# Odd-layer attention: q, k and z projected directly in transposed (feature by token) layout, with per-head weight blocks and a broadcast row scale

A Trainium2 kernel in Tile, reviewed for correctness before it was run.

## The reference

~~~python
import math
import jax, jax.numpy as jnp
from jax import lax
import numpy as np
D_MODEL = 2048
BATCH = 1
SEQ = 256
DEPTH = 2
CHUNK = 64
N_LEFT_CHUNKS = 8
BAND = (N_LEFT_CHUNKS + 1) * CHUNK
A_HEADS = 16
A_HEAD_DIM = 64
A_WIDTH = A_HEADS * A_HEAD_DIM
MAX_REL = 128
N_REL = 2 * MAX_REL + 1
S5_WIDTH = D_MODEL // 2
S5_GROUP = 16
S5_GROUPS = S5_WIDTH // S5_GROUP
S5_STATE = 64
DT_MIN = 0.001
DT_MAX = 0.1
C_HEADS = 16
C_HEAD_DIM = 128
C_WIDTH = C_HEADS * C_HEAD_DIM
Q_BLOCK = 128
EVEN_MIX = A_WIDTH + S5_WIDTH
W_IN_EVEN = 3 * A_WIDTH + S5_WIDTH + A_WIDTH + S5_WIDTH
W_IN_ODD = 3 * C_WIDTH + C_WIDTH + C_HEADS
N_EVEN = (DEPTH + 1) // 2
N_ODD = DEPTH // 2
EPS = 1e-6
kernel_name = "hybrid_chunked_attn_s5_fox_encoder"
def rmsnorm(x, g):
    xf = x.astype(jnp.float32)
    y = xf * lax.rsqrt(jnp.mean(xf * xf, axis=-1, keepdims=True) + EPS)
    return (y * g.astype(jnp.float32)).astype(x.dtype)
def chunked_relpos_attention(q, k, v, rel_bias):
    b, l, h, dh = q.shape
    nc = l // CHUNK
    qc = q.reshape(b, nc, CHUNK, h, dh)
    pad = ((0, 0), (N_LEFT_CHUNKS, 0), (0, 0), (0, 0), (0, 0))
    kc = jnp.pad(k.reshape(b, nc, CHUNK, h, dh), pad)
    vc = jnp.pad(v.reshape(b, nc, CHUNK, h, dh), pad)
    band_idx = jnp.arange(nc)[:, None] + jnp.arange(N_LEFT_CHUNKS + 1)[None, :]
    kb = jnp.take(kc, band_idx, axis=1).reshape(b, nc, BAND, h, dh)
    vb = jnp.take(vc, band_idx, axis=1).reshape(b, nc, BAND, h, dh)
    scale = 1.0 / math.sqrt(dh)
    s = jnp.einsum('bcqhd,bckhd->bhcqk', qc, kb).astype(jnp.float32) * scale
    rel = jnp.arange(CHUNK)[:, None] + N_LEFT_CHUNKS * CHUNK - jnp.arange(BAND)[None, :]
    rel_idx = jnp.clip(rel, -MAX_REL, MAX_REL) + MAX_REL
    bias = rel_bias.astype(jnp.float32)[:, rel_idx]
    key_chunk = jnp.arange(nc)[:, None] - N_LEFT_CHUNKS + jnp.arange(BAND)[None, :] // CHUNK
    valid = key_chunk >= 0
    s = s + bias[None, :, None]
    s = jnp.where(valid[None, None, :, None, :], s, -jnp.inf)
    p = jax.nn.softmax(s, axis=-1).astype(v.dtype)
    o = jnp.einsum('bhcqk,bckhd->bcqhd', p, vb)
    return o.reshape(b, l, h * dh)
def s5_ssm(u, lam_re, lam_im, log_dt, b_re, b_im, c_re, c_im, d_skip):
    bsz, l, _ = u.shape
    uf = u.astype(jnp.float32).reshape(bsz, l, S5_GROUPS, S5_GROUP)
    lr = lam_re.astype(jnp.float32)
    li = lam_im.astype(jnp.float32)
    dt = jnp.exp(log_dt.astype(jnp.float32))[:, None]
    mag = jnp.exp(lr * dt)
    ang = li * dt
    a_re = mag * jnp.cos(ang)
    a_im = mag * jnp.sin(ang)
    den = lr * lr + li * li
    nr = a_re - 1.0
    ni = a_im
    coef_re = (nr * lr + ni * li) / den
    coef_im = (ni * lr - nr * li) / den
    br = b_re.astype(jnp.float32)
    bi = b_im.astype(jnp.float32)
    bb_re = coef_re[..., None] * br - coef_im[..., None] * bi
    bb_im = coef_re[..., None] * bi + coef_im[..., None] * br
    bu_re = jnp.einsum('blgc,gpc->blgp', uf, bb_re)
    bu_im = jnp.einsum('blgc,gpc->blgp', uf, bb_im)
    a_re_t = jnp.broadcast_to(a_re, (1, l, S5_GROUPS, S5_STATE))
    a_im_t = jnp.broadcast_to(a_im, (1, l, S5_GROUPS, S5_STATE))
    def combine(e1, e2):
        ar1, ai1, xr1, xi1 = e1
        ar2, ai2, xr2, xi2 = e2
        return (ar2 * ar1 - ai2 * ai1,
                ar2 * ai1 + ai2 * ar1,
                ar2 * xr1 - ai2 * xi1 + xr2,
                ar2 * xi1 + ai2 * xr1 + xi2)
    _, _, xr, xi = lax.associative_scan(combine, (a_re_t, a_im_t, bu_re, bu_im), axis=1)
    y = (jnp.einsum('blgp,gcp->blgc', xr, c_re.astype(jnp.float32))
         - jnp.einsum('blgp,gcp->blgc', xi, c_im.astype(jnp.float32))
         + d_skip.astype(jnp.float32) * uf)
    return y.reshape(bsz, l, S5_WIDTH)
def forgetting_attention(q, k, v, log_f):
    b, l, h, dh = q.shape
    nqb = l // Q_BLOCK
    cum = jnp.cumsum(log_f, axis=1).transpose(0, 2, 1)
    qb = q.reshape(b, nqb, Q_BLOCK, h, dh).transpose(1, 0, 3, 2, 4)
    cq = cum.reshape(b, h, nqb, Q_BLOCK).transpose(2, 0, 1, 3)
    kpos = jnp.arange(l)
    scale = 1.0 / math.sqrt(dh)
    def block(args):
        qi, cqi, bi = args
        s = jnp.einsum('bhqd,bkhd->bhqk', qi, k).astype(jnp.float32) * scale
        s = s + cqi[..., None] - cum[:, :, None, :]
        qpos = bi * Q_BLOCK + jnp.arange(Q_BLOCK)
        s = jnp.where(kpos[None, :] <= qpos[:, None], s, -jnp.inf)
        p = jax.nn.softmax(s, axis=-1).astype(v.dtype)
        return jnp.einsum('bhqk,bkhd->bqhd', p, v)
    o = lax.map(block, (qb, cq, jnp.arange(nqb)))
    return o.transpose(1, 0, 2, 3, 4).reshape(b, l, h * dh)
def even_layer(x, norm_g, w_in, rel_bias, lam_re, lam_im, log_dt, b_re, b_im,
               c_re, c_im, d_skip, w_glu, b_glu, w_out):
    bsz, l, _ = x.shape
    hn = rmsnorm(x, norm_g)
    proj = hn @ w_in
    cuts = [A_WIDTH, 2 * A_WIDTH, 3 * A_WIDTH, 3 * A_WIDTH + S5_WIDTH,
            4 * A_WIDTH + S5_WIDTH]
    q, k, v, u, z_a, z_b = jnp.split(proj, cuts, axis=-1)
    shp = (bsz, l, A_HEADS, A_HEAD_DIM)
    o_a = chunked_relpos_attention(q.reshape(shp), k.reshape(shp), v.reshape(shp), rel_bias)
    o_a = o_a * jax.nn.silu(z_a)
    y = jax.nn.gelu(s5_ssm(u, lam_re, lam_im, log_dt, b_re, b_im, c_re, c_im, d_skip).astype(x.dtype))
    o_b = y * jax.nn.sigmoid(y @ w_glu + b_glu)
    o_b = o_b * jax.nn.silu(z_b)
    return x + jnp.concatenate([o_a, o_b], axis=-1) @ w_out
def odd_layer(x, norm_g, w_in, b_forget, w_out):
    bsz, l, _ = x.shape
    hn = rmsnorm(x, norm_g)
    proj = hn @ w_in
    cuts = [C_WIDTH, 2 * C_WIDTH, 3 * C_WIDTH, 4 * C_WIDTH]
    q, k, v, z, f_logit = jnp.split(proj, cuts, axis=-1)
    log_f = jax.nn.log_sigmoid((f_logit + b_forget).astype(jnp.float32))
    shp = (bsz, l, C_HEADS, C_HEAD_DIM)
    o = forgetting_attention(q.reshape(shp), k.reshape(shp), v.reshape(shp), log_f)
    o = o * jax.nn.silu(z)
    return x + o @ w_out
def setup_inputs(seed: int = 0) -> dict:
    key = jax.random.key(seed)
    ks = jax.random.split(key, 20)
    f32 = jnp.float32
    x = jax.random.normal(ks[0], (BATCH, SEQ, D_MODEL), f32)
    norm_even_g = 1.0 + 0.05 * jax.random.normal(ks[1], (N_EVEN, D_MODEL), f32)
    w_in_even = jax.random.normal(ks[2], (N_EVEN, D_MODEL, W_IN_EVEN), f32) * D_MODEL ** -0.5
    rel_bias = 0.2 * jax.random.normal(ks[3], (N_EVEN, A_HEADS, N_REL), f32)
    n = jnp.arange(S5_STATE, dtype=f32)
    s5_lambda_re = -0.5 + 0.01 * jax.random.normal(ks[4], (N_EVEN, S5_GROUPS, S5_STATE), f32)
    s5_lambda_im = math.pi * n + 0.01 * jax.random.normal(ks[5], (N_EVEN, S5_GROUPS, S5_STATE), f32)
    s5_log_dt = jax.random.uniform(ks[6], (N_EVEN, S5_GROUPS), f32,
                                   math.log(DT_MIN), math.log(DT_MAX))
    s5_b_re = jax.random.normal(ks[7], (N_EVEN, S5_GROUPS, S5_STATE, S5_GROUP), f32) * (2 * S5_GROUP) ** -0.5
    s5_b_im = jax.random.normal(ks[8], (N_EVEN, S5_GROUPS, S5_STATE, S5_GROUP), f32) * (2 * S5_GROUP) ** -0.5
    s5_c_re = jax.random.normal(ks[9], (N_EVEN, S5_GROUPS, S5_GROUP, S5_STATE), f32) * (2 * S5_STATE) ** -0.5
    s5_c_im = jax.random.normal(ks[10], (N_EVEN, S5_GROUPS, S5_GROUP, S5_STATE), f32) * (2 * S5_STATE) ** -0.5
    s5_d = 0.5 * jax.random.normal(ks[11], (N_EVEN, S5_GROUPS, S5_GROUP), f32)
    w_glu = jax.random.normal(ks[12], (N_EVEN, S5_WIDTH, S5_WIDTH), f32) * S5_WIDTH ** -0.5
    b_glu = 0.02 * jax.random.normal(ks[13], (N_EVEN, S5_WIDTH), f32)
    w_out_even = jax.random.normal(ks[14], (N_EVEN, EVEN_MIX, D_MODEL), f32) * EVEN_MIX ** -0.5
    norm_odd_g = 1.0 + 0.05 * jax.random.normal(ks[15], (N_ODD, D_MODEL), f32)
    w_in_odd = jax.random.normal(ks[16], (N_ODD, D_MODEL, W_IN_ODD), f32) * D_MODEL ** -0.5
    b_forget = jax.random.uniform(ks[17], (N_ODD, C_HEADS), f32, 1.0, 4.0)
    w_out_odd = jax.random.normal(ks[18], (N_ODD, C_WIDTH, D_MODEL), f32) * C_WIDTH ** -0.5
    final_norm_g = 1.0 + 0.05 * jax.random.normal(ks[19], (D_MODEL,), f32)
    return {"x": x, "norm_even_g": norm_even_g, "w_in_even": w_in_even, "rel_bias": rel_bias,
            "s5_lambda_re": s5_lambda_re, "s5_lambda_im": s5_lambda_im, "s5_log_dt": s5_log_dt,
            "s5_b_re": s5_b_re, "s5_b_im": s5_b_im, "s5_c_re": s5_c_re, "s5_c_im": s5_c_im,
            "s5_d": s5_d, "w_glu": w_glu, "b_glu": b_glu, "w_out_even": w_out_even,
            "norm_odd_g": norm_odd_g, "w_in_odd": w_in_odd, "b_forget": b_forget,
            "w_out_odd": w_out_odd, "final_norm_g": final_norm_g}
def reference(x, norm_even_g, w_in_even, rel_bias, s5_lambda_re, s5_lambda_im, s5_log_dt,
              s5_b_re, s5_b_im, s5_c_re, s5_c_im, s5_d, w_glu, b_glu, w_out_even,
              norm_odd_g, w_in_odd, b_forget, w_out_odd, final_norm_g):
    for layer in range(DEPTH):
        i = layer // 2
        if layer % 2 == 0:
            x = even_layer(x, norm_even_g[i], w_in_even[i], rel_bias[i], s5_lambda_re[i],
                           s5_lambda_im[i], s5_log_dt[i], s5_b_re[i], s5_b_im[i], s5_c_re[i],
                           s5_c_im[i], s5_d[i], w_glu[i], b_glu[i], w_out_even[i])
        else:
            x = odd_layer(x, norm_odd_g[i], w_in_odd[i], b_forget[i], w_out_odd[i])
    return rmsnorm(x, final_norm_g)
_drawn_inputs = setup_inputs
def setup_inputs(seed=0):
    import zlib
    import numpy as np
    out = dict(_drawn_inputs(seed))
    spreads = {}
    factors = {'norm_even_g': 6.609,
     'rel_bias': 4.688,
     's5_lambda_re': 64.0,
     's5_lambda_im': 58.68,
     's5_log_dt': 59.672,
     's5_b_re': 64.0,
     's5_b_im': 64.0,
     's5_c_re': 64.0,
     's5_c_im': 64.0,
     'w_glu': 5.592,
     'b_glu': 64.0,
     'norm_odd_g': 2.805}
    for name, (base, spread) in spreads.items():
        noise = np.random.default_rng([zlib.crc32(name.encode()), seed]).standard_normal(out[name].shape)
        drawn = base * np.exp(spread * noise) if base else spread * noise
        out[name] = __import__('jax').numpy.asarray(drawn.astype(out[name].dtype))
    for name, factor in factors.items():
        out[name] = (out[name] * factor).astype(out[name].dtype)
    return out
~~~

## The kernel before

This version passed the check below.

Parts that the change does not touch are left out, as marked.

~~~python
import math
from contextlib import ExitStack
import concourse.bass as bass
import concourse.tile as tile
from concourse import mybir
from concourse._compat import with_exitstack
from concourse.masks import make_identity
F32 = mybir.dt.float32
F32R = mybir.dt.float32r
AF = mybir.ActivationFunctionType
ALU = mybir.AluOpType
AX = mybir.AxisListType
PSUM = bass.MemoryType.PSUM
DRAM = bass.MemoryType.DRAM
P = 128
L = 256
D = 2048
NT = 512
CK = 2
EPS = 1e-6
NEG = -1.0e30
LOWEST = -3.0e38
AH, AD = 16, 64
CH, CD = 16, 128
G, GC, PS5 = 64, 16, 64
TC, NCH = 8, 32
NGQ = 16
# ... lines 28 to 32 left out
MAGIC = 12582912.0
PI_F = 3.1415925
SPLIT_AHEAD = 3000
@with_exitstack
def trunk(ctx: ExitStack, tc: tile.TileContext, a, out: bass.AP):
    nc = tc.nc
    const = ctx.enter_context(tc.tile_pool(name="const", bufs=1))
    wp = ctx.enter_context(tc.tile_pool(name="wp", bufs=3))
    actp = ctx.enter_context(tc.tile_pool(name="actp", bufs=1))
    dram = ctx.enter_context(tc.tile_pool(name="dram", bufs=1, space=DRAM))
    ps_acc = ctx.enter_context(tc.tile_pool(name="ps_acc", bufs=3, space=PSUM))
    ps_tr = ctx.enter_context(tc.tile_pool(name="ps_tr", bufs=3, space=PSUM))
    ps_sc = ctx.enter_context(tc.tile_pool(name="ps_sc", bufs=2, space=PSUM))
    warm = const.tile([P, 1], F32, name="warm")
    nc.vector.memset(warm, 0.0)
    nc.scalar.activation(warm, warm, AF.Exp)
    gE = const.tile([P, 16], F32, name="gE")
    nc.sync.dma_start(gE, a["gE"])
    xin = a["x"].rearrange("(t p) d -> p t d", p=P)
    ident = const.tile([P, P], F32, name="ident")
    make_identity(nc, ident)
    gO = const.tile([P, 16], F32, name="gO")
    nc.gpsimd.dma_start(gO, a["gO"])
    mhalf = const.tile([P, 2], F32, name="mhalf")
    nc.gpsimd.memset(mhalf, -0.5)
    def rstd_of(parts, name, n=2):
        ms, r, c = (const.tile([P, n], F32, name=f"{w}_{name}") for w in ("ms", "rs", "rc"))
        nc.vector.tensor_reduce(ms, parts, axis=AX.X, op=ALU.add)
        nc.vector.tensor_scalar(ms, ms, 1.0 / D, EPS, op0=ALU.mult, op1=ALU.add)
        nc.gpsimd.tensor_tensor(r, ms, mhalf[:, 0:n], op=ALU.pow)
        nc.vector.tensor_tensor(c, r, r, op=ALU.mult)
        nc.vector.tensor_tensor(c, c, ms, op=ALU.mult)
        nc.vector.tensor_scalar(c, c, -0.5, 1.5, op0=ALU.mult, op1=ALU.add)
        nc.vector.tensor_tensor(r, r, c, op=ALU.mult)
        return r
    def vexp(pool, dst, src, n, key):
        V = nc.vector
        xc, kf, r, p_ = (pool.tile([P, n], F32, name=f"ve{i}_{key}", tag=f"ve{i}", bufs=1) for i in range(4))
        ki = pool.tile([P, n], mybir.dt.int32, name=f"vei_{key}", tag="vei", bufs=1)
        V.tensor_scalar(xc, src, 89.0, -90.0, op0=ALU.min, op1=ALU.max)
        V.tensor_scalar(kf, xc, 1.0 / math.log(2.0), MAGIC, op0=ALU.mult, op1=ALU.add)
        V.tensor_scalar(kf, kf, MAGIC, -127.0, op0=ALU.subtract, op1=ALU.max)
        V.scalar_tensor_tensor(r, kf, -LN2_1, xc, op0=ALU.mult, op1=ALU.add)
        V.scalar_tensor_tensor(r, kf, -LN2_2, r, op0=ALU.mult, op1=ALU.add)
        V.tensor_scalar(kf, kf, 127.0, None, op0=ALU.add)
        V.tensor_copy(ki, kf)
        V.tensor_scalar(ki, ki, 23, None, op0=ALU.logical_shift_left)
        V.tensor_scalar(p_, r, 1.0 / 5040.0, None, op0=ALU.mult)
        for c in (1.0 / 720.0, 1.0 / 120.0, 1.0 / 24.0, 1.0 / 6.0, 0.5, 1.0):
            V.scalar_tensor_tensor(p_, p_, c, r, op0=ALU.add, op1=ALU.mult)
        V.scalar_tensor_tensor(dst, p_, 1.0, ki.bitcast(F32), op0=ALU.add, op1=ALU.mult)
    def split_T(src, c, g, dh, dl, name):
        for half in range(2):
            pt = ps_tr.tile([P, 2, L], F32, name=f"pt_{name}_{c}_{half}", tag="tr")
            for kk in range(2):
                kb = c * 4 + half * 2 + kk
                for t in range(2):
                    nc.tensor.transpose(pt[:, kk, t * P:(t + 1) * P],
                                        src[:, t, kb * P:(kb + 1) * P], ident)
            for kk in range(2):
                kb = c * 4 + half * 2 + kk
                nc.scalar.activation(dh[:, kb, :], pt[:, kk, :], AF.Copy, scale=g[:, kb:kb + 1])
                nc.vector.scalar_tensor_tensor(dl[:, kb, :], pt[:, kk, :], g[:, kb:kb + 1],
                                               dh[:, kb, :].bitcast(F32), op0=ALU.mult, op1=ALU.subtract)
    wpos = [0]
    def next_w(split=None, dst=None):
        i = wpos[0]
        wpos[0] += 1
        raw = wp.tile([P, CK * NT], F32, name=f"wr_{i}", tag="wr", bufs=4)
        if dst:
            wh, wl = dst
        else:
            wh = wp.tile([P, CK * NT], F32R, name=f"wh_{i}", tag="wh", bufs=3)
            wl = wp.tile([P, CK * NT], F32R, name=f"wl_{i}", tag="wl", bufs=3)
        step = NT if split else CK * NT
        for o in range(0, CK * NT, step):
            c = slice(o, o + step)
            nc.sync.dma_start(raw[:, c], a["w"][i][:, c])
            if split:
                split(o // NT)
            with tc.high_priority(offset=SPLIT_AHEAD):
                nc.scalar.activation(wh[:, c], raw[:, c], AF.Copy)
                nc.vector.tensor_tensor(wl[:, c], raw[:, c], wh[:, c].bitcast(F32), op=ALU.subtract)
        return wh, wl
    def project(ah, al, nkb, name, ready=None, by_token=False):
        acc = [ps_acc.tile([P, NT], F32, name=f"acc_{name}_{t}", tag="acc") for t in range(2)]
        def block(kb, wh, wl, t):
            c = slice(kb % CK * NT, (kb % CK + 1) * NT)
            sh, sl = ah[:, kb, t * P:(t + 1) * P], al[:, kb, t * P:(t + 1) * P]
            nc.tensor.matmul(acc[t], sh, wh[:, c], start=kb == 0, stop=False)
            nc.tensor.matmul(acc[t], sh, wl[:, c], start=False, stop=False)
            nc.tensor.matmul(acc[t], sl, wh[:, c], start=False, stop=kb == nkb - 1)
        if by_token:
            for t in range(2):
                for kb in range(nkb):
                    block(kb, *ready[kb // CK], t)
        else:
            for kc in range(nkb // CK):
                wh, wl = ready[kc] if ready else next_w()
                for kb in range(kc * CK, (kc + 1) * CK):
                    for t in range(2):
                        block(kb, wh, wl, t)
        return acc
    xTh = actp.tile([P, 16, L], F32R, name="xTh", tag="ah")
    xTl = actp.tile([P, 16, L], F32R, name="xTl", tag="al")
    l0 = ctx.enter_context(ExitStack())
    l0p = l0.enter_context(tc.tile_pool(name="l0p", bufs=1))
    s5bx, s5ax = ExitStack(), ExitStack()
    s5b = s5bx.enter_context(tc.tile_pool(name="s5b", bufs=1, side="right", reuse_waits="tile"))
    s5 = s5ax.enter_context(tc.tile_pool(name="s5", bufs=1, side="right", reuse_waits="tile"))
    xt = s5b.tile([P, 2, D], F32, name="xt", tag="X")
    xr = [s5b.tile([P, 8, L], F32, name=f"xTr_{c}", tag=t_) for c, t_ in enumerate(("un", "uT"))]
    pre = []
    def x_block(kb):
        src = xr[kb // 8][:, kb % 8, :]
        nc.scalar.activation(xTh[:, kb, :], src, AF.Copy, scale=gE[:, kb:kb + 1])
        nc.vector.scalar_tensor_tensor(xTl[:, kb, :], src, gE[:, kb:kb + 1],
                                       xTh[:, kb, :].bitcast(F32), op0=ALU.mult, op1=ALU.subtract)
    for k0, k1 in ((0, 2), (2, 4), (4, 8), (8, 12), (12, 16)):
        nc.sync.dma_start(xr[k0 // 8][:, k0 % 8:k0 % 8 + k1 - k0, :], a["xT"][:, k0:k1, :])
        if k0 == 0:
            pre.append(next_w(split=x_block))
            continue
        for kb in range(k0, k1):
            x_block(kb)
        pre.append(next_w())
        if k0 != 2:
            pre.append(next_w())
    r0 = r0q = None
    def rms0(xt):
        parts = const.tile([P, 2, 1], F32, name="ssp0")
        for t in range(2):
            nc.scalar.activation(xt[:, t, :], xt[:, t, :], AF.Square, accum_out=parts[:, t, :])
        r = rstd_of(parts, "0")
        rq = const.tile([P, 2], F32, name="r0q")
        nc.vector.tensor_scalar(rq, r, 1.0 / math.sqrt(AD), None, op0=ALU.mult)
        return r, rq
    u_d = dram.tile([L, G * GC], F32, name="u_d")
    y_d = dram.tile([L, G * GC], F32, name="y_d")
    k_d = dram.tile([NGQ, P, 2 * TC * GC], F32, name="k_d")
    m_d = dram.tile([8, P, 8, TC * GC], F32, name="m_d")
    uts = []
    for n in range(2):
        if n == 1:
            pre = [next_w() for _ in range(3)]
            for t in range(2):
                tc.keep_in_program_order(nc.sync.dma_start(xt[:, t, :], xin[:, t, :]))
                pre += [next_w() for _ in range(2)]
            r0, r0q = rms0(xt)
            pre.append(next_w())
            for t in range(2):
                nc.vector.tensor_scalar(uts[t], uts[t], r0[:, t:t + 1], None, op0=ALU.mult)
                nc.sync.dma_start(u_d[t * P:(t + 1) * P, 0:NT], uts[t])
        acc = project(xTh, xTl, 16, f"u{n}", pre)
        for t in range(2):
            ut = s5b.tile([P, NT], F32, name=f"ut_{n}_{t}", tag="ut", bufs=3)
            uts.append(ut)
            if n == 0:
                nc.scalar.copy(ut, acc[t])
            else:
                nc.scalar.activation(ut, acc[t], AF.Copy, scale=r0[:, t:t + 1])
                nc.sync.dma_start(u_d[t * P:(t + 1) * P, NT:], ut)
        if n == 0:
            def sm(name):
                return s5.tile([P, G], F32, name=name, tag="sm_" + name)
            lr, li, dt = sm("lr"), sm("li"), sm("dt")
            for h in range(2):
                nc.gpsimd.dma_start(lr[h * 64:(h + 1) * 64, :], a["s5lr"])
                nc.gpsimd.dma_start(li[h * 64:(h + 1) * 64, :], a["s5li"])
            nc.gpsimd.dma_start(dt, a["s5dt"].to_broadcast([P, G]))
            dcol = s5.tile([P, NGQ], F32, name="dcol")
            nc.gpsimd.dma_start(dcol, a["s5d"])
            sgn = s5.tile([P, 1], F32, name="sgn")
            nc.vector.memset(sgn[0:64, :], -1.0)
            nc.vector.memset(sgn[64:128, :], 1.0)
            nsgn = s5.tile([P, 1], F32, name="nsgn")
            nc.vector.memset(nsgn[0:64, :], 1.0)
            nc.vector.memset(nsgn[64:128, :], -1.0)
            ddiag = s5.tile([P, NGQ, GC], F32, name="ddiag")
            dmask = s5.tile([P, GC], F32, name="dmask")
# ... lines 213 to 217 left out
            V = nc.vector
# ... lines 219 to 234 left out
            pr = s5.tile([P, 9, G], F32, name="pr")
            pi = s5.tile([P, 9, G], F32, name="pi")
# ... lines 237 to 240 left out
            tp = s5.tile([P, 4, G], F32, name="tp")
# ... lines 242 to 252 left out
            psg = s5.tile([P, 9, G], F32, name="psg")
            V.tensor_scalar(psg, pi, sgn, None, op0=ALU.mult)
            den, nr, cr, ci, cs, ncs = (s5.tile([P, G], F32, name=n_, tag="sm_" + t_) for n_, t_ in (
# ... lines 256 to 271 left out
            e2 = s5b.tile([P, 2, G], F32, name="e2")
            V.tensor_copy(e2[:, 0, :], psg[:, 8, :])
            V.tensor_scalar(e2[:, 1, :], psg[:, 8, :], -1.0, None, op0=ALU.mult)
            e1t = s5b.tile([P, G], F32, name="e1t")
            V.tensor_copy(e1t, pr[:, 8, :])
            m_in = []
            def tables(e):
                s0 = e * 8
                W = nc.gpsimd
                bc = s5.tile([P, 8, 4, GC], F32, name=f"bc_{e}", tag="bc", bufs=2)
                bd = nc.sync.dma_start(bc, a["s5bc"][:, s0:s0 + 8])
                if e == 0:
                    tc.keep_in_program_order(bd)
                def gb(t_):
                    return t_[:, s0:s0 + 8].unsqueeze(2).to_broadcast([P, 8, GC])
                bb = s5.tile([P, 8, 32], F32, name=f"bb_{e}", tag="bb", bufs=2)
                W.memset(bb, 0.0)
                bw = s5.tile([P, 8, GC], F32, name=f"bw_{e}", tag="bw", bufs=2)
                tt = s5.tile([P, 8, GC], F32, name=f"tt_{e}", tag="tt", bufs=1)
                cc = s5.tile([P, 2, 8, GC], F32, name=f"cc_{e}", tag="cc", bufs=2)
# ... lines 292 to 298 left out
                nc.scalar.activation(cc[:, 1], bc[:, :, 3, :], AF.Copy, scale=-1.0)
                def pw(t_, sl):
                    n_ = len(range(9)[sl])
                    return (t_[:, sl, s0:s0 + 8].rearrange("p l s -> p s l").unsqueeze(3)
                            .to_broadcast([P, 8, n_, GC]))
                w1 = s5.tile([P, 8, TC, GC], F32, name=f"w1_{e}", tag="w1", bufs=2)
                tw = s5.tile([P, 8, 9, GC], F32, name=f"tw_{e}", tag="tw", bufs=1)
# ... lines 306 to 311 left out
                mx = s5.tile([P, 8, 9, GC], F32, name=f"mx_{e}", tag="mx", bufs=2)
                tm = s5.tile([P, 8, 9, GC], F32, name=f"tm_{e}", tag="tm", bufs=1)
# ... lines 314 to 318 left out
                mi_ = s5b.tile([P, 8, P], F32, name=f"min_{e}", tag="min", bufs=4)
                for q in range(2):
                    pm = ps_tr.tile([P, 4, P], F32, name=f"pm_{e}_{q}", tag="tr")
# ... lines 322 to 325 left out
                pk = ps_sc.tile([P, 2, P], F32, name=f"pk_{e}", tag="sc")
# ... lines 327 to 332 left out
                ks = s5.tile([P, 2, 2 * P], F32, name=f"ks_{e}", tag="ks", bufs=1)
# ... lines 334 to 337 left out
            NE_EARLY = 3
            for e in range(NE_EARLY):
                tables(e)
    un = s5b.tile([P, TC, G * GC // 4], F32, name="un", tag="un")
# ... lines 342 to 344 left out
    uT = s5b.tile([P, NGQ, P], F32, name="uT")
    for b in range(4):
        un4 = s5b.tile([P, 4, TC, GC], F32, name=f"un4_{b}", tag="un4", bufs=1)
        nc.scalar.copy(un4, un[:, :, b * 64:(b + 1) * 64].rearrange("p j (k c) -> p k j c", c=GC))
        pu = ps_tr.tile([P, 4, P], F32, name=f"pu_{b}", tag="tr")
# ... lines 350 to 352 left out
    X = s5b.tile([P, 2, G, NCH + 1], F32, name="X")
    nc.gpsimd.memset(X[:, :, :, 0:1], 0.0)
    for e in range(8):
        if e >= NE_EARLY:
            tables(e)
        pv = ps_sc.tile([P, 2, P], F32, name=f"pv_{e}", tag="sc")
# ... lines 359 to 362 left out
        vs = s5b.tile([P, 2, 2, P], F32, name=f"vs_{e}", tag="vs", bufs=2)
# ... lines 364 to 366 left out
        pt = ps_tr.tile([P, 2, 2, P], F32, name=f"pvt_{e}", tag="tr")
# ... lines 368 to 375 left out
    st1 = s5b.tile([P, 2, G], F32, name="st1")
    st2 = s5b.tile([P, 2, G], F32, name="st2")
# ... lines 378 to 383 left out
    zb = l0p.tile([P, 2, 2 * NT], F32, name="zb")
    zaT = l0p.tile([P, 8, L], F32, name="zaT")
    def gate(z_, nm, n):
        acc = project(xTh, xTl, 16, f"{nm}{n}")
        for t in range(2):
            nc.scalar.activation(z_[:, t, n * NT:(n + 1) * NT], acc[t], AF.Silu, scale=r0[:, t:t + 1])
    gate(zb, "zb", 0)
    for n in range(2):
        acc = project(xTh, xTl, 16, f"za{n}")
        for t in range(2):
            zt = s5b.tile([P, NT], F32, name=f"za_{n}_{t}", tag="ut", bufs=3)
            nc.scalar.activation(zt, acc[t], AF.Silu, scale=r0[:, t:t + 1])
            pz = ps_tr.tile([P, 4, P], F32, name=f"pz_{n}_{t}", tag="tr")
# ... lines 397 to 399 left out
    at = l0.enter_context(tc.tile_pool(name="at", bufs=2, reuse_waits="tile"))
    yTh = at.tile([P, 8, L], F32R, name="yTh", bufs=1)
    yTl = at.tile([P, 8, L], F32R, name="yTl", bufs=1)
    def scores(qT, kT, rows, keys):
        pscs = [ps_sc.tile([P, 3, P], F32, name=f"psc_{key}", tag="sc") for key in keys]
# ... lines 405 to 409 left out
    def probs(pool, psc, bias0, bias1, key, scaled=False):
        lg = pool.tile([P, 3, P], F32, name=f"lg_{key}", tag="lg")
        mx_ = pool.tile([P, 2], F32, name=f"mx_{key}", tag="mxs", bufs=3)
# ... lines 413 to 416 left out
        nm = pool.tile([P, 2], F32, name=f"nm_{key}", tag="nms", bufs=3)
        nc.vector.tensor_scalar(nm, mx_, -1.0, None, op0=ALU.mult)
        sm_ = pool.tile([P, 2], F32, name=f"sm_{key}", tag="sms", bufs=3)
        nc.scalar.activation(lg[:, 0, :], lg[:, 0, :], AF.Exp, bias=nm[:, 0:1], accum_out=sm_[:, 0:1])
        nc.scalar.activation(lg[:, 1:3, :], lg[:, 1:3, :], AF.Exp, bias=nm[:, 1:2], accum_out=sm_[:, 1:2])
        rs = pool.tile([P, 2], F32, name=f"rs_{key}", tag="rss", bufs=10)
# ... lines 423 to 426 left out
        pp = ps_tr.tile([P, 3, P], F32, name=f"pp_{key}", tag="tr")
        for b in range(3):
            nc.tensor.transpose(pp[:, b, :], lg[:, b, :], ident)
        pT = pool.tile([P, 3, P], F32, name=f"pT_{key}", tag="pT", bufs=5)
        nc.vector.tensor_copy(pT, pp)
        return pT, rs
    def out_T(o_, w, dh, dl, kb, key):
        po = ps_tr.tile([P, L], F32, name=f"po_{key}", tag="tr")
# ... lines 435 to 438 left out
    def s5_final():
        yn = s5b.tile([P, TC, 256], F32, name="yn", tag="un")
        for e in range(8):
            tt_ = s5b.tile([P, 8, P], F32, name=f"T_{e}", tag="min", bufs=4)
# ... lines 443 to 447 left out
            mo = s5b.tile([P, 8, P], F32, name=f"mo_{e}", tag="min", bufs=4)
            nc.sync.dma_start(mo, m_d[e])
            py = ps_sc.tile([P, 2, TC, GC], F32, name=f"py_{e}", tag="sc")
# ... lines 451 to 465 left out
        for hh in range(2):
            for ih in range(2):
                py = ps_tr.tile([P, 4, P], F32, name=f"pyt_{hh}_{ih}", tag="tr")
                for k in range(4):
                    nc.tensor.transpose(py[:, k, :], yn[:, ih * 4 + k, hh * P:(hh + 1) * P], ident)
                src = py.rearrange("p i (g n) -> p g n i", n=NCH)
                def dst(t_):
                    return (t_.rearrange("p (g h) (n i) -> p h g n i", h=2, i=TC)
                            [:, hh, :, :, ih * 4:ih * 4 + 4])
# ... lines 475 to 477 left out
    for hf in range(2):
        q = at.tile([P, 2, NT], F32, name=f"q_{hf}", tag="qk")
# ... lines 480 to 482 left out
        k = at.tile([P, 2, NT], F32, name=f"k_{hf}", tag="qk")
# ... lines 484 to 487 left out
        for hp in range(4):
            pqk = ps_tr.tile([P, 2, L], F32, name=f"pqk_{hf}_{hp}", tag="tr")
            for w, src in ((0, q), (1, k)):
                for t in range(2):
                    nc.tensor.transpose(pqk[:, w, t * P:(t + 1) * P], src[:, t, hp * P:(hp + 1) * P], ident)
            qkT = at.tile([P, 2, L], F32, name=f"qkT_{hf}_{hp}", tag="qkT")
            nc.scalar.copy(qkT, pqk)
            bt = at.tile([P, 2, L], F32, name=f"bt_{hf}_{hp}", tag="bt")
            h0 = hf * 8 + hp * 2
            nc.sync.dma_start(bt, bass.AP(rbx.tensor, rbx.offset + h0 * 384, [[1, P], [384, 2], [1, L]]))
            nc.gpsimd.memset(bt[0:64, :, 0:64], NEG)
            pscs = scores(qkT[:, 0, :], qkT[:, 1, :], [slice(0, 64), slice(64, 128)], [f"a{h0}", f"a{h0 + 1}"])
            for hh in range(2):
                work.append(probs(at, pscs[hh], bt[:, hh, P - 1::-1], bt[:, hh, ::-1], f"a{h0 + hh}", scaled=True))
        if hf == 0:
            s5_final()
            s5bx.close()
            res = ctx.enter_context(tc.tile_pool(name="res", bufs=1, side="right", reuse_waits="tile"))
            x = res.tile([P, 2, D], F32, name="xr")
            catx = l0.enter_context(tc.tile_pool(name="catx", bufs=1, side="right", reuse_waits="tile"))
            cTh = catx.tile([P, 16, L], F32R, name="cTh")
            cTl = catx.tile([P, 16, L], F32R, name="cTl")
        v = at.tile([P, 2, NT], F32, name=f"v_{hf}", tag="v", bufs=1)
        acc = project(xTh, xTl, 16, f"v{hf}")
        for t in range(2):
            nc.scalar.activation(v[:, t, :], acc[t], AF.Copy, scale=r0[:, t:t + 1])
        for hp in range(4):
            kb = hf * 4 + hp
            po = ps_sc.tile([P, L], F32, name=f"poa_{hf}_{hp}", tag="sc")
            for b in range(2):
                for hh in range(2):
                    pT = work[hp * 2 + hh][0]
                    c = slice(hh * 64, hh * 64 + 64)
                    vc = slice(hp * P + hh * 64, hp * P + hh * 64 + 64)
                    if b == 0:
                        nc.tensor.matmul(po[c, :], v[:, 0, vc], pT[:, 0:2, :], start=True, stop=False,
                                         tile_position=(0, hh * 64))
                    else:
                        nc.tensor.matmul(po[c, P:L], v[:, 1, vc], pT[:, 2, :], start=False, stop=True,
                                         tile_position=(0, hh * 64))
            og = at.tile([P, L], F32, name=f"og_{hf}_{hp}", tag="og", bufs=4)
            nc.vector.tensor_tensor(og, po, zaT[:, kb, :], op=ALU.mult)
            nc.scalar.copy(cTh[:, kb, :], og)
            nc.vector.tensor_tensor(cTl[:, kb, :], og, cTh[:, kb, :].bitcast(F32), op=ALU.subtract)
    gate(zb, "zb", 1)
    for n in range(2):
        c = slice(n * NT, (n + 1) * NT)
        y = catx.tile([P, 2, NT], F32, name=f"y_{n}")
        nc.sync.dma_start(y, y_d[:, c].rearrange("(t p) f -> p t f", p=P))
        nc.gpsimd.tensor_tensor(zb[:, :, c], zb[:, :, c], y, op=ALU.mult)
    for n in range(2):
        bg = at.tile([P, NT], F32, name=f"bg_{n}", tag="bt")
        nc.sync.dma_start(bg, a["bglu"][:, n * NT:(n + 1) * NT].to_broadcast([P, NT]))
        acc = project(yTh, yTl, 8, f"glu{n}")
        ob = at.tile([P, 2, NT], F32, name=f"ob_{n}", tag="qk")
        for t in range(2):
# ... lines 544 to 546 left out
        for k in range(4):
            out_T(ob[:, :, k * P:(k + 1) * P], P, cTh, cTl, 8 + n * 4 + k, f"b{n}_{k}")
    x1Th = actp.tile([P, 16, L], F32R, name="x1Th", tag="ah")
    x1Tl = actp.tile([P, 16, L], F32R, name="x1Tl", tag="al")
    ssp1 = const.tile([P, 2, 4], F32, name="ssp1")
    for n in range(4):
        acc = project(cTh, cTl, 16, f"oe{n}")
        tc.keep_in_program_order(nc.sync.dma_start(x[:, :, n * NT:(n + 1) * NT], xin[:, :, n * NT:(n + 1) * NT]))
        for t in range(2):
            xs = x[:, t, n * NT:(n + 1) * NT]
            nc.vector.tensor_tensor(xs, acc[t], xs, op=ALU.add)
            sq = wp.tile([P, NT], F32, name=f"sq1_{n}_{t}", tag="sq", bufs=2)
            nc.scalar.activation(sq, xs, AF.Square, accum_out=ssp1[:, t, n:n + 1])
        split_T(x, n, gO, x1Th, x1Tl, "x1")
    l0.close()
    l1 = ctx.enter_context(tc.tile_pool(name="l1", bufs=2))
    r1 = rstd_of(ssp1, "1")
    r1q = const.tile([P, 2], F32, name="r1q")
    nc.vector.tensor_scalar(r1q, r1, 1.0 / math.sqrt(CD), None, op0=ALU.mult)
    oTh = l1.tile([P, 16, L], F32R, name="oTh", bufs=1)
    oTl = l1.tile([P, 16, L], F32R, name="oTl", bufs=1)
    def forget():
        tri = l1.tile([P, 3 * P], F32, name="tri", bufs=1)
        nc.gpsimd.memset(tri[:, 0:P], 0.0)
        nc.gpsimd.memset(tri[:, P:3 * P], 1.0)
        nc.gpsimd.affine_select(tri[:, P:2 * P], tri[:, P:2 * P], pattern=[[1, P]], compare_op=ALU.is_ge,
                                fill=0.0, base=0, channel_multiplier=-1)
        wfr = l1.tile([P, 16 * CH], F32, name="wfr", bufs=1)
        nc.sync.dma_start(wfr, a["wf"])
        wfh = l1.tile([P, 16, CH], F32R, name="wfh", bufs=1)
        wfl = l1.tile([P, 16, CH], F32R, name="wfl", bufs=1)
        wf3 = wfr.rearrange("p (k h) -> p k h", h=CH)
        nc.scalar.copy(wfh, wf3)
        nc.vector.tensor_tensor(wfl, wf3, wfh.bitcast(F32), op=ALU.subtract)
        bf = l1.tile([P, CH], F32, name="bf", bufs=1)
        nc.sync.dma_start(bf, a["bf"].to_broadcast([P, CH]))
        pf = ps_sc.tile([P, L], F32, name="pf", tag="sc")
        for kb in range(16):
            nc.tensor.matmul(pf[0:CH, :], wfh[:, kb, :], x1Th[:, kb, :], start=kb == 0, stop=False)
            nc.tensor.matmul(pf[0:CH, :], wfl[:, kb, :], x1Th[:, kb, :], start=False, stop=False)
            nc.tensor.matmul(pf[0:CH, :], wfh[:, kb, :], x1Tl[:, kb, :], start=False, stop=kb == 15)
        fsb = l1.tile([CH, L], F32, name="fsb", bufs=1)
        nc.scalar.copy(fsb, pf[0:CH, :])
        pft = ps_tr.tile([P, 2, CH], F32, name="pft", tag="tr")
        for t in range(2):
            nc.tensor.transpose(pft[:, t, :], fsb[:, t * P:(t + 1) * P], ident[0:CH, 0:CH])
        fx = l1.tile([P, 2, CH], F32, name="fx", bufs=1)
        for t in range(2):
            nc.vector.scalar_tensor_tensor(fx[:, t, :], pft[:, t, :], r1[:, t:t + 1], bf, op0=ALU.mult, op1=ALU.add)
        lf = l1.tile([P, 2, CH], F32, name="lf", bufs=1)
        nc.scalar.activation(lf, fx, AF.Abs)
        lf2, fx2 = lf.rearrange("p t h -> p (t h)"), fx.rearrange("p t h -> p (t h)")
        fe = l1.tile([P, 2 * CH], F32, name="fe", bufs=1)
        fl = l1.tile([P, 2 * CH], F32, name="fl", bufs=1)
        nc.vector.tensor_scalar(fe, lf2, -1.0, None, op0=ALU.mult)
        vexp(l1, fe, fe, 2 * CH, "fe")
        nc.vector.tensor_scalar(fe, fe, 1.0, None, op0=ALU.add)
        nc.scalar.activation(fl, fe, AF.Ln)
        nc.vector.tensor_scalar(lf2, fl, -1.0, None, op0=ALU.mult)
        vexp(l1, lf2, lf2, 2 * CH, "fl")
        nc.vector.tensor_tensor(fe, fe, lf2, op=ALU.mult)
        nc.vector.scalar_tensor_tensor(fl, fe, -1.0, fl, op0=ALU.add, op1=ALU.add)
        nc.vector.scalar_tensor_tensor(lf2, fx2, 0.0, fl, op0=ALU.min, op1=ALU.subtract)
        pc = ps_sc.tile([P, 2, CH], F32, name="pc", tag="sc")
        U = tri[:, P:2 * P]
        nc.tensor.matmul(pc[:, 0, :], U, lf[:, 0, :], start=True, stop=True)
        nc.tensor.matmul(pc[:, 1, :], tri[:, 2 * P:3 * P], lf[:, 0, :], start=True, stop=False)
        nc.tensor.matmul(pc[:, 1, :], U, lf[:, 1, :], start=False, stop=True)
        cum = l1.tile([P, 2, CH], F32, name="cum", bufs=1)
        nc.vector.tensor_copy(cum, pc)
        pct = ps_sc.tile([P, L], F32, name="pct", tag="sc")
        nc.tensor.matmul(pct[0:CH, :], lf[:, 0, :], tri[:, P:3 * P], start=True, stop=False)
        nc.tensor.matmul(pct[0:CH, :], lf[:, 1, :], tri[:, 0:2 * P], start=False, stop=True)
        nck = l1.tile([CH, L], F32, name="nck", bufs=1)
        nc.scalar.activation(nck, pct[0:CH, :], AF.Copy, scale=-1.0)
        nck_d = dram.tile([CH, L], F32, name="nck_d")
        nc.sync.dma_start(nck_d, nck)
        return cum, nck_d
    for g in range(4):
        q = l1.tile([P, 2, NT], F32, name=f"cq_{g}", tag="cqk")
        acc = project(x1Th, x1Tl, 16, f"cq{g}")
        for t in range(2):
            nc.scalar.activation(q[:, t, :], acc[t], AF.Copy, scale=r1q[:, t:t + 1])
        if g == 0:
            cum, nck_d = forget()
        k = l1.tile([P, 2, NT], F32, name=f"ck_{g}", tag="cqk")
        acc = project(x1Th, x1Tl, 16, f"ck{g}")
        for t in range(2):
            nc.scalar.activation(k[:, t, :], acc[t], AF.Copy, scale=r1[:, t:t + 1])
        ckb = l1.tile([P, 4, L], F32, name=f"ckb_{g}", tag="ckb")
        nc.sync.dma_start(ckb, nck_d[g * 4:g * 4 + 4, :].rearrange("h l -> (h l)").unsqueeze(0)
                          .to_broadcast([P, 4 * L]))
        work = []
        for hh in range(4):
            h = g * 4 + hh
            pqk = ps_tr.tile([P, 2, L], F32, name=f"pcqk_{h}", tag="tr")
            for w, src in ((0, q), (1, k)):
                for t in range(2):
                    nc.tensor.transpose(pqk[:, w, t * P:(t + 1) * P], src[:, t, hh * P:(hh + 1) * P], ident)
            qkT = l1.tile([P, 2, L], F32, name=f"cqkT_{h}", tag="cqkT")
            nc.scalar.copy(qkT, pqk)
            bt = l1.tile([P, 3, P], F32, name=f"cbt_{h}", tag="cbt")
            W = nc.gpsimd
            W.tensor_scalar(bt[:, 0, :], ckb[:, hh, 0:P], cum[:, 0, h:h + 1], None, op0=ALU.add)
            W.tensor_scalar(bt[:, 1:3, :], ckb[:, hh, :], cum[:, 1, h:h + 1], None, op0=ALU.add)
            for b in (0, 2):
                W.affine_select(bt[:, b, :], bt[:, b, :], pattern=[[-1, P]], compare_op=ALU.is_ge,
                                fill=NEG, base=0, channel_multiplier=1)
            psc, = scores(qkT[:, 0, :], qkT[:, 1, :], [slice(0, P)], [f"c{h}"])
            work.append(probs(l1, psc, bt[:, 0, :], bt[:, 1:3, :], f"c{h}"))
        v = l1.tile([P, 2, NT], F32, name=f"cv_{g}", tag="cv", bufs=1)
        acc = project(x1Th, x1Tl, 16, f"cv{g}")
        for t in range(2):
            nc.scalar.activation(v[:, t, :], acc[t], AF.Copy, scale=r1[:, t:t + 1])
        z = l1.tile([P, 2, NT], F32, name=f"cz_{g}", tag="cz", bufs=1)
        acc = project(x1Th, x1Tl, 16, f"cz{g}")
        for t in range(2):
            nc.scalar.activation(z[:, t, :], acc[t], AF.Silu, scale=r1[:, t:t + 1])
        for hh in range(4):
            h = g * 4 + hh
            pT, rs = work[hh]
            po = ps_sc.tile([P, 2, P], F32, name=f"poc_{h}", tag="sc")
            og = l1.tile([P, 2, P], F32, name=f"cog_{h}", tag="cog")
            vc = slice(hh * P, (hh + 1) * P)
            nc.tensor.matmul(po[:, 0, :], pT[:, 0, :], v[:, 0, vc], start=True, stop=True)
            nc.tensor.matmul(po[:, 1, :], pT[:, 1, :], v[:, 0, vc], start=True, stop=False)
            nc.tensor.matmul(po[:, 1, :], pT[:, 2, :], v[:, 1, vc], start=False, stop=True)
            for t in range(2):
                nc.vector.scalar_tensor_tensor(og[:, t, :], po[:, t, :], rs[:, t:t + 1], z[:, t, vc],
                                               op0=ALU.mult, op1=ALU.mult)
            out_T(og, P, oTh, oTl, h, f"c{h}")
    gF = l1.tile([P, D], F32, name="gF", bufs=1)
    nc.sync.dma_start(gF, a["gF"].to_broadcast([P, D]))
    ssp2 = const.tile([P, 2, 4], F32, name="ssp2")
    ov = out.rearrange("(t p) d -> p t d", p=P)
    def add_tile(n, acc, t):
        xs = x[:, t, n * NT:(n + 1) * NT]
        nc.vector.tensor_tensor(xs, acc[t], xs, op=ALU.add)
        sq = wp.tile([P, NT], F32, name=f"sq2_{n}_{t}", tag="sq", bufs=2)
        nc.scalar.activation(sq, xs, AF.Square, accum_out=ssp2[:, t, n:n + 1])
        return xs
    for n in range(3):
        acc = project(oTh, oTl, 16, f"oo{n}")
        for t in range(2):
            xs = add_tile(n, acc, t)
            nc.gpsimd.tensor_tensor(xs, xs, gF[:, n * NT:(n + 1) * NT], op=ALU.mult)
    lh = actp.tile([P, 4, CK * NT], F32R, name="lh", tag="ah")
    ll = actp.tile([P, 4, CK * NT], F32R, name="ll", tag="al")
    lx = [l1.tile([P, CK * NT], F32R, name=f"lx{i}", tag="cqk") for i in range(2)]
    held = [next_w(dst=None if i < 3 else (lh[:, i - 3, :], ll[:, i - 3, :]) if i < 7 else lx) for i in range(8)]
    acc = project(oTh, oTl, 16, "oo3", held, by_token=True)
    for t in range(2):
        xs = add_tile(3, acc, t)
        r2 = rstd_of(ssp2[:, t:t + 1, :], f"2{t}", 1)
        nc.vector.scalar_tensor_tensor(xs, xs, r2, gF[:, 3 * NT:], op0=ALU.mult, op1=ALU.mult)
        nc.sync.dma_start(ov[:, t, 3 * NT:], xs)
        for c in range(3):
            xs = x[:, t, c * NT:(c + 1) * NT]
            if c == 0:
                nc.scalar.activation(xs, xs, AF.Copy, scale=r2)
            else:
                nc.vector.tensor_scalar(xs, xs, r2, None, op0=ALU.mult)
            nc.sync.dma_start(ov[:, t, c * NT:(c + 1) * NT], xs)
def _lay(inputs):
    import numpy as np
    f = {k: np.asarray(v) for k, v in inputs.items()}
    def tiles(w, n0, n1):
        w = w[:, n0 * NT:n1 * NT]
        K, N = w.shape
        w = w.reshape(K // (CK * P), CK, P, N // NT, NT).transpose(3, 0, 2, 1, 4)
        return w.reshape(-1, P, CK * NT)
    we, wo = f["w_in_even"][0], f["w_in_odd"][0]
    q, k, v, u, za, zb = 0, 2, 4, 6, 8, 10
    order = [u, u + 1, zb, za, za + 1, q, k, v, q + 1, k + 1, v + 1, zb + 1]
    parts = [tiles(we, n, n + 1) for n in order]
    parts.append(tiles(f["w_glu"][0], 0, 2))
    parts.append(tiles(f["w_out_even"][0], 0, 4))
    for g in range(4):
        parts += [tiles(wo, n, n + 1) for n in (g, 4 + g, 8 + g, 12 + g)]
    parts.append(tiles(f["w_out_odd"][0], 0, 4))
    perm = np.array([(s % 4) * NGQ + s // 4 for s in range(G)])
    def lanes(re, im):
        return np.concatenate([re, im], 0)
    bre, bim = (f[n][0].transpose(1, 0, 2)[:, perm] for n in ("s5_b_re", "s5_b_im"))
    cre, cim = (f[n][0].transpose(2, 0, 1)[:, perm] for n in ("s5_c_re", "s5_c_im"))
    bc = np.stack([lanes(bre, bim), lanes(bim, bre), lanes(cre, cim), lanes(cim, cre)], 2)
    d = f["s5_d"][0].reshape(4, NGQ, GC).transpose(0, 2, 1)
    dpad = np.zeros((4, 32, NGQ), d.dtype)
    dpad[:, :GC] = d
    rb = f["rel_bias"][0]
    ext = np.concatenate([rb[:, 1:], np.repeat(rb[:, 256:], 128, 1)], 1)
    return {
        "x": f["x"][0],
        "xT": f["x"][0].T.reshape(16, P, L).transpose(1, 0, 2),
        "w": np.concatenate(parts, 0),
        "wf": wo[:, 4 * D:].reshape(16, P, CH).transpose(1, 0, 2).reshape(P, 16 * CH),
        "gE": f["norm_even_g"][0].reshape(16, P).T,
        "gO": f["norm_odd_g"][0].reshape(16, P).T,
        "gF": f["final_norm_g"].reshape(1, D),
        "rbx": ext,
        "bglu": f["b_glu"],
        "bf": f["b_forget"],
        "s5lr": f["s5_lambda_re"][0][perm].T,
        "s5li": f["s5_lambda_im"][0][perm].T,
        "s5dt": f["s5_log_dt"][0][perm].reshape(1, G),
        "s5d": dpad.reshape(P, NGQ),
        "s5bc": bc,
    }
def _build(arrays):
    import concourse.bacc as bacc
    nc = bacc.Bacc("TRN2", target_bir_lowering=False, num_devices=1)
    aps = {n: nc.dram_tensor(f"in_{n}_dram", v.shape, mybir.dt.from_np(v.dtype), kind="ExternalInput").ap()
           for n, v in arrays.items()}
    out = nc.dram_tensor("out_0_dram", (L, D), F32, kind="ExternalOutput").ap()
    with tile.TileContext(nc, schedule_with_timeline_sim=True) as tc:
        trunk(tc, aps, out)
    return nc
def kernel(**inputs):
    import numpy as np
    from concourse.bass_utils import run_bass_kernel_spmd
    arrays = {n: np.ascontiguousarray(v) for n, v in _lay(inputs).items()}
    nc = _build(arrays)
    r = run_bass_kernel_spmd(nc, [{f"in_{n}_dram": v for n, v in arrays.items()}], core_ids=[0])
    return r.results[0]["out_0_dram"].reshape(1, L, D)
~~~

## The change

The odd layer used to project q, k and z with tokens on partitions, then transpose q and k per head and transpose the gated output back. The change makes the weights the stationary operand, so `project_T` yields features by tokens at once, and the weight stream is repacked per head by `blocks`. The RMS factor, formerly a per-partition scale, becomes a row broadcast over partitions (`rb`, `rbq`), built with a ones-times-diagonal matmul. Probabilities are normalised before their transpose, and the value matmul, with `v` now the stationary operand, gives the output already in the layout the last projection needs.

~~~diff
--- before.py
+++ after.py
@@ -131,8 +131,20 @@
                 wh, wl = ready[kc] if ready else next_w()
                 for kb in range(kc * CK, (kc + 1) * CK):
                     for t in range(2):
                         block(kb, wh, wl, t)
+        return acc
+    def project_T(ah, al, nkb, name):
+        acc = ps_acc.tile([P, L], F32, name=f"accT_{name}", tag="acc")
+        per = CK * NT // P
+        for kc in range(nkb // per):
+            wh, wl = next_w()
+            for b in range(per):
+                kb = kc * per + b
+                c = slice(b * P, (b + 1) * P)
+                nc.tensor.matmul(acc, wh[:, c], ah[:, kb, :], start=kb == 0, stop=False)
+                nc.tensor.matmul(acc, wh[:, c], al[:, kb, :], start=False, stop=False)
+                nc.tensor.matmul(acc, wl[:, c], ah[:, kb, :], start=False, stop=kb == nkb - 1)
         return acc
     xTh = actp.tile([P, 16, L], F32R, name="xTh", tag="ah")
     xTl = actp.tile([P, 16, L], F32R, name="xTl", tag="al")
     l0 = ctx.enter_context(ExitStack())
@@ -560,10 +572,8 @@
         split_T(x, n, gO, x1Th, x1Tl, "x1")
     l0.close()
     l1 = ctx.enter_context(tc.tile_pool(name="l1", bufs=2))
     r1 = rstd_of(ssp1, "1")
-    r1q = const.tile([P, 2], F32, name="r1q")
-    nc.vector.tensor_scalar(r1q, r1, 1.0 / math.sqrt(CD), None, op0=ALU.mult)
     oTh = l1.tile([P, 16, L], F32R, name="oTh", bufs=1)
     oTl = l1.tile([P, 16, L], F32R, name="oTl", bufs=1)
     def forget():
         tri = l1.tile([P, 3 * P], F32, name="tri", bufs=1)
@@ -621,61 +631,64 @@
         nc.scalar.activation(nck, pct[0:CH, :], AF.Copy, scale=-1.0)
         nck_d = dram.tile([CH, L], F32, name="nck_d")
         nc.sync.dma_start(nck_d, nck)
         return cum, nck_d
+    ones = l1.tile([P, P], F32, name="ones", bufs=1)
+    nc.gpsimd.memset(ones, 1.0)
+    dg = l1.tile([P, 2, P], F32, name="dg", bufs=1)
+    prb = ps_tr.tile([P, 2, P], F32, name="prb", tag="tr")
+    for t in range(2):
+        nc.vector.tensor_scalar(dg[:, t, :], ident, r1[:, t:t + 1], None, op0=ALU.mult)
+        nc.tensor.matmul(prb[:, t, :], ones, dg[:, t, :], start=True, stop=True)
+    rb = l1.tile([P, L], F32, name="rb", bufs=1)
+    rbq = l1.tile([P, L], F32, name="rbq", bufs=1)
+    prb2 = prb.rearrange("p t l -> p (t l)")
+    nc.scalar.copy(rb, prb2)
+    nc.scalar.activation(rbq, prb2, AF.Copy, scale=1.0 / math.sqrt(CD))
     for g in range(4):
-        q = l1.tile([P, 2, NT], F32, name=f"cq_{g}", tag="cqk")
-        acc = project(x1Th, x1Tl, 16, f"cq{g}")
-        for t in range(2):
-            nc.scalar.activation(q[:, t, :], acc[t], AF.Copy, scale=r1q[:, t:t + 1])
-        if g == 0:
-            cum, nck_d = forget()
-        k = l1.tile([P, 2, NT], F32, name=f"ck_{g}", tag="cqk")
-        acc = project(x1Th, x1Tl, 16, f"ck{g}")
-        for t in range(2):
-            nc.scalar.activation(k[:, t, :], acc[t], AF.Copy, scale=r1[:, t:t + 1])
-        ckb = l1.tile([P, 4, L], F32, name=f"ckb_{g}", tag="ckb")
-        nc.sync.dma_start(ckb, nck_d[g * 4:g * 4 + 4, :].rearrange("h l -> (h l)").unsqueeze(0)
-                          .to_broadcast([P, 4 * L]))
+        ckb = None
         work = []
         for hh in range(4):
             h = g * 4 + hh
-            pqk = ps_tr.tile([P, 2, L], F32, name=f"pcqk_{h}", tag="tr")
-            for w, src in ((0, q), (1, k)):
-                for t in range(2):
-                    nc.tensor.transpose(pqk[:, w, t * P:(t + 1) * P], src[:, t, hh * P:(hh + 1) * P], ident)
             qkT = l1.tile([P, 2, L], F32, name=f"cqkT_{h}", tag="cqkT")
-            nc.scalar.copy(qkT, pqk)
+            acc = project_T(x1Th, x1Tl, 16, f"cq{h}")
+            nc.vector.tensor_tensor(qkT[:, 0, :], acc, rbq, op=ALU.mult)
+            if h == 0:
+                cum, nck_d = forget()
+            acc = project_T(x1Th, x1Tl, 16, f"ck{h}")
+            nc.vector.tensor_tensor(qkT[:, 1, :], acc, rb, op=ALU.mult)
+            if hh == 0:
+                ckb = l1.tile([P, 4, L], F32, name=f"ckb_{g}", tag="ckb")
+                nc.sync.dma_start(ckb, nck_d[g * 4:g * 4 + 4, :].rearrange("h l -> (h l)").unsqueeze(0)
+                                  .to_broadcast([P, 4 * L]))
             bt = l1.tile([P, 3, P], F32, name=f"cbt_{h}", tag="cbt")
             W = nc.gpsimd
             W.tensor_scalar(bt[:, 0, :], ckb[:, hh, 0:P], cum[:, 0, h:h + 1], None, op0=ALU.add)
             W.tensor_scalar(bt[:, 1:3, :], ckb[:, hh, :], cum[:, 1, h:h + 1], None, op0=ALU.add)
             for b in (0, 2):
                 W.affine_select(bt[:, b, :], bt[:, b, :], pattern=[[-1, P]], compare_op=ALU.is_ge,
                                 fill=NEG, base=0, channel_multiplier=1)
             psc, = scores(qkT[:, 0, :], qkT[:, 1, :], [slice(0, P)], [f"c{h}"])
-            work.append(probs(l1, psc, bt[:, 0, :], bt[:, 1:3, :], f"c{h}"))
-        v = l1.tile([P, 2, NT], F32, name=f"cv_{g}", tag="cv", bufs=1)
+            work.append(probs(l1, psc, bt[:, 0, :], bt[:, 1:3, :], f"c{h}", scaled=True))
+        v = l1.tile([P, 2, NT], F32, name=f"cv_{g}", tag="cv", bufs=2)
         acc = project(x1Th, x1Tl, 16, f"cv{g}")
         for t in range(2):
             nc.scalar.activation(v[:, t, :], acc[t], AF.Copy, scale=r1[:, t:t + 1])
-        z = l1.tile([P, 2, NT], F32, name=f"cz_{g}", tag="cz", bufs=1)
-        acc = project(x1Th, x1Tl, 16, f"cz{g}")
-        for t in range(2):
-            nc.scalar.activation(z[:, t, :], acc[t], AF.Silu, scale=r1[:, t:t + 1])
         for hh in range(4):
             h = g * 4 + hh
-            pT, rs = work[hh]
-            po = ps_sc.tile([P, 2, P], F32, name=f"poc_{h}", tag="sc")
-            og = l1.tile([P, 2, P], F32, name=f"cog_{h}", tag="cog")
+            acc = project_T(x1Th, x1Tl, 16, f"cz{h}")
+            z = l1.tile([P, L], F32, name=f"cz_{h}", tag="cz", bufs=2)
+            nc.vector.tensor_tensor(z, acc, rb, op=ALU.mult)
+            nc.scalar.activation(z, z, AF.Silu)
+            pT = work[hh][0]
+            po = ps_sc.tile([P, L], F32, name=f"poc_{h}", tag="sc")
             vc = slice(hh * P, (hh + 1) * P)
-            nc.tensor.matmul(po[:, 0, :], pT[:, 0, :], v[:, 0, vc], start=True, stop=True)
-            nc.tensor.matmul(po[:, 1, :], pT[:, 1, :], v[:, 0, vc], start=True, stop=False)
-            nc.tensor.matmul(po[:, 1, :], pT[:, 2, :], v[:, 1, vc], start=False, stop=True)
-            for t in range(2):
-                nc.vector.scalar_tensor_tensor(og[:, t, :], po[:, t, :], rs[:, t:t + 1], z[:, t, vc],
-                                               op0=ALU.mult, op1=ALU.mult)
-            out_T(og, P, oTh, oTl, h, f"c{h}")
+            nc.tensor.matmul(po, v[:, 0, vc], pT[:, 0:2, :], start=True, stop=False)
+            nc.tensor.matmul(po[:, P:L], v[:, 1, vc], pT[:, 2, :], start=False, stop=True)
+            og = l1.tile([P, L], F32, name=f"cog_{h}", tag="cog")
+            nc.vector.tensor_tensor(og, po, z, op=ALU.mult)
+            nc.scalar.copy(oTh[:, h, :], og)
+            nc.vector.tensor_tensor(oTl[:, h, :], og, oTh[:, h, :].bitcast(F32), op=ALU.subtract)
     gF = l1.tile([P, D], F32, name="gF", bufs=1)
     nc.sync.dma_start(gF, a["gF"].to_broadcast([P, D]))
     ssp2 = const.tile([P, 2, 4], F32, name="ssp2")
     ov = out.rearrange("(t p) d -> p t d", p=P)
@@ -714,16 +727,24 @@
         w = w[:, n0 * NT:n1 * NT]
         K, N = w.shape
         w = w.reshape(K // (CK * P), CK, P, N // NT, NT).transpose(3, 0, 2, 1, 4)
         return w.reshape(-1, P, CK * NT)
+    def blocks(w, n):
+        w = w[:, n * NT:(n + 1) * NT]
+        K = w.shape[0]
+        per = CK * NT // P
+        w = w.reshape(K // (per * P), per, P, 4, P).transpose(3, 0, 2, 1, 4)
+        return w.reshape(4, -1, P, CK * NT)
     we, wo = f["w_in_even"][0], f["w_in_odd"][0]
     q, k, v, u, za, zb = 0, 2, 4, 6, 8, 10
     order = [u, u + 1, zb, za, za + 1, q, k, v, q + 1, k + 1, v + 1, zb + 1]
     parts = [tiles(we, n, n + 1) for n in order]
     parts.append(tiles(f["w_glu"][0], 0, 2))
     parts.append(tiles(f["w_out_even"][0], 0, 4))
     for g in range(4):
-        parts += [tiles(wo, n, n + 1) for n in (g, 4 + g, 8 + g, 12 + g)]
+        parts.append(np.stack([blocks(wo, g), blocks(wo, 4 + g)], 1).reshape(-1, P, CK * NT))
+        parts.append(tiles(wo, 8 + g, 9 + g))
+        parts.append(blocks(wo, 12 + g).reshape(-1, P, CK * NT))
     parts.append(tiles(f["w_out_odd"][0], 0, 4))
     perm = np.array([(s % 4) * NGQ + s // 4 for s in range(G)])
     def lanes(re, im):
         return np.concatenate([re, im], 0)
~~~

## The check

The check is the build for the chip, then a run in the instruction-level simulator with its race detector on. The run must end, and the outputs must be finite and agree with the reference within bounds. The ways it can end:

A. it passes
B. a data race: two accesses to the same memory (SBUF, PSUM or DRAM) that nothing orders, a PSUM bank conflict among them
C. a semaphore race: a wait that different increments can meet, or an increment or clear that is not ordered with a wait and can change what the wait sees
D. deadlock or hang: instructions wait on each other for ever, whether the build finds the cycle, the simulator stops, or the run times out
E. NaN or inf turns up in an output or on the way
F. wrong values: finite, but they differ from the reference by more than the check allows
G. a read of memory that was never written or still holds another tile's data, or an access out of bounds
H. the build refuses the kernel: no space, an operand or instruction that the hardware rules do not allow, or a check of the builder such as low-precision accumulation
I. the chip stops the program with an error

## The review, before the run

**Weight stream.** This is the riskiest part, because a wrong order gives finite wrong numbers.
- `blocks` reshapes K×512 to (2, 8, 128, 4, 128) and transposes to (head, kc, p, b, col). Chunk kc, columns `b * P:(b + 1) * P`, therefore holds rows (8·kc + b)·128 + p of that head.
- `project_T` uses `kb = kc * per + b` with `per` = 1024/128 = 8, which is the same mapping.
- `np.stack([blocks(wo, g), blocks(wo, 4 + g)], 1)` flattens to q0 q0 k0 k0 q1 q1 and so on. The loop consumes two chunks for q, then two for k, per head.
- v stays in `tiles` form with 8 chunks, and z takes 4×2 in a later loop. That is 16 + 8 + 8 = 32 per group, as before, so `w_out_odd` still starts at the right index. `forget()` takes nothing from this stream.

**Matmul shapes.** `wh[:, c]` is [128, 128] stationary and `ah[:, kb, :]` is [128, 256] moving, so the result is [128, 256] fp32, 1 KiB of one bank. Both operands are float32r, as in `forget()`, which already uses weights as the stationary side. `start` is set only at kb 0 on the first product, and all three split products are kept.

**Row scale.** `dg[:, t, :]` is `ident` times `r1[:, t:t + 1]`, and ones.T @ dg puts r1 of token j in column j on every partition. The two `start=True` matmuls share a bank, but the first group is complete before the second clears written-bits. As the Trainium skill's page "PSUM — Partial Sum Buffer" says, only bits are cleared, not data. Both scalar reads cover the whole tile, so they follow both writes. `r1q` has no remaining reader.

**Scores and values.** `qkT` keeps its old layout, so `scores` is unaffected. `pT` blocks are keys × queries. `pT[:, 0:2, :]` against `v[:, 0, vc]` covers all 256 queries, and block 2 adds the second key tile on `po[:, P:L]`. This is the sequence the even layer already runs. Old code applied `rs` per query after the product. `scaled=True` must now apply it earlier, and the even layer relies on the same path because it discards the returned `rs`.

**Output.** `og` is feature × token, `z` matches it, and `oTh[:, h, :]` receives what `out_T` used to produce. The high part is rounded by ScalarE and the remainder subtracted, as for `cTh` and `cTl`.

**Slots.**
- `acc` has 3 banks; `project_T` takes one and the v projection takes two.
- `pT` has 5 slots for 4 live tiles. Head (g+1, 1) waits for the value matmul of (g, 0), which is earlier in the code.
- `wh` and `wl` have 3 slots, and two chunks serve each `project_T` projection in order.
- `ckb` is written at hh 0 and read by all four heads, with two slots.
- The `cqk` tag now serves only the two `lx` tiles, so they wait on nothing.
- `lh` and `ll` still wait for `x1Th` and `x1Tl`; the last z projection comes earlier in the code, so there is no cycle.

**SBUF space.** The pool `l1` gains `ones`, `dg`, `rb` and `rbq` (3.5 KiB) and a second `cv` slot (4 KiB), and `cz` shrinks by 2 KiB. That makes about 97 KiB for `l1`. With `wp` 44, `actp` 32, `x` 16 and small constants, the sum is about 191 KiB. The skill's "SBUF — State Buffer" page gives about 208 KiB usable.

**Ordering.** Every new buffer is a pool tile, so accesses are tracked. The in-place Silu on `z` follows the vector multiply. `nck_d` is written before the first `ckb` load in code order, and `cum` is set at h 0 before its first use.

**Numerics.** q gets r1/√128, k gets r1, and z is multiplied by r1 before Silu, which is algebraically the old computation. Bias and mask code is unchanged, with maxima still subtracted.

The place deserving the least trust is the pairing of `blocks` order with the `next_w` sequence, followed by the `scaled=True` body that is not shown. The first traces correctly and the second is exercised by the even layer.

A 0.92, B 0.01, C 0.005, D 0.015, E 0.005, F 0.025, G 0.005, H 0.01, I 0.005

Forecast: A

## The result

The version passed the check. It also gave the right result on a Trainium2 chip.

## Which parts matter

Each of these was run through the same check:

- the change without its part at lines 661 to 677 (from `z = l1.tile([P, 2, NT], F32, name=f"cz_{g}", tag="cz", bufs=1)`) of the kernel before: gave wrong values ("output 0 (1, 256, 2048): relative error 2.430e-01 (under 2e-2 is asked for); farthest at (0, 109, 675): -0.3021732270717621 for 0.9713048338890076")

## Why

**Weight order.** `blocks` reshapes to `(K // (per * P), per, P, 4, P)` and transposes to (head, chunk, p, b, col).
- `project_T` reads the same order back: `kb = kc * per + b` with `per` = 8 and columns `slice(b * P, (b + 1) * P)`.
- The stack on axis 1 gives q, q, k, k for each head. The loop runs `cq{h}` and then `ck{h}`, two chunks each.
- Stacking on axis 0 would have put all q chunks before all k chunks. The shapes would still fit, and the products would be wrong.
- A group uses 4·(2 + 2) chunks for q and k, 8 for v and 4·2 for z. That is 32, as before, so `w_out_odd` is still reached at the right index.

**What the run with a part left out decides.** In it the old z projection, value matmuls and `out_T` stayed, while the host packing and `scaled=True` were the new ones.
- The old `project` also takes 8 chunks for z, so the stream keeps step and nothing is read out of range.
- It takes columns `kb % CK * NT` to be 512 output features of one 128-row block. The packed chunk holds eight row blocks of one head, so z is wrong.
- The old tail also multiplies by `rs` again, although `scaled=True` suggests the probabilities are already normalised. The body of `probs` that uses `scaled` is left out, so this second cause is likely but not proved.
- The result was finite and wrong: relative error 2.430e-01 against 2e-2. The run does not split the error between the two causes. It shows that this part has to change together with the rest.

**Row scale.** With tokens on the free axis, `r1` can no longer be a per-partition scale. `dg` holds r1 on a diagonal, and `nc.tensor.matmul(prb[:, t, :], ones, dg[:, t, :], start=True, stop=True)` puts r1 of token j in column j on every partition. The second `start=True` clears only written-bits of the shared bank, and the first group is already complete. Keeping `scale=r1[:, t:t + 1]` on transposed data would have scaled features by token factors (not run).

**Normalisation.** Queries now lie on the free axis of `po`, so `rs`, one value per query partition, could not be applied there as a per-partition scalar. The call passes `scaled=True` and discards `rs`, as the even layer does. Without that flag the output would have stayed unnormalised (not run).

**Value product.** `pT[:, 0:2, :]` holds key tile 0 against both query tiles, and `pT[:, 2, :]` holds key tile 1 against query tile 1. The first matmul starts all 256 columns and the second adds only on `po[:, P:L]`. With `start=True` on the second, its columns would have lost the first key tile's share (not run).

**Operands and order.** Each new `tensor_tensor` multiply has one PSUM input (`acc` or `po`) and one SBUF input (`rbq`, `rb` or `z`). The Trainium skill's "PSUM — Partial Sum Buffer" page says a second PSUM tensor input is read as zeros. All new buffers are pool tiles, so the framework orders their accesses. The check with its race detector passed.

**Slots.** A group keeps 4 `pT` tiles live in 5 slots. The sixth tile, head 1 of the second group, waits for the value matmul of head 0 of the first, which stands earlier in the code.

## On a chip

Nothing is left open on correctness for the inputs that were run: the version also gave the right result on a Trainium2 chip. That rests on the reported result; no timing of either version is shown, so whether the new layout is faster is unsettled.

## The review in hindsight

The forecast was right. The deciding step was matching `blocks` with `project_T` index by index and then counting 16 + 8 + 8 = 32 chunks per group. The run with a part left out agrees with that, though it mixes two possible causes: the host packing and the consuming loops have to agree, and in that run the mismatch ended in finite wrong values rather than in a build error. The review put F highest among the failures and named the pairing of `blocks` order with `next_w` as the place deserving least trust, and the `scaled=True` body next. Those are the two contracts which that run could break.

No real flaw stands out. Its claim about the unseen `scaled=True` path was an inference from the even layer discarding `rs`, and it said so. The pass now supports it.

## What to carry to other kernels

When a change swaps which matmul operand is stationary, check the host packing against the consuming loop index by index, and count chunks per trip. Here an old consumer took the same number of chunks from the new packing and gave only a wrong number, so an equal count is not proof of an equal layout. Also find every per-row scale, such as an RMS factor or a softmax denominator, and see that each is applied exactly once to every tensor that needs it and along the axis where its index now lies.
